# Rescheduling the second token half's output projection and normalisation, staging its attention heads through DRAM during the first down projection, with small reorderings in the FFN

A Trainium2 kernel in Tile, reviewed for correctness before it was run.

## The reference

~~~python
import jax, jax.numpy as jnp
from jax import lax
import numpy as np
D_MODEL = 1024
BATCH = 1
SEQ = 2048
DEPTH = 1
RET_HEADS = 8
RET_HEAD_DIM = 64
RET_WIDTH = RET_HEADS * RET_HEAD_DIM
RET_CHUNK = 128
MLA_HEADS = 8
MLA_NOPE_DIM = 64
MLA_ROPE_DIM = 32
MLA_V_DIM = 64
MLA_Q_RANK = 256
MLA_KV_RANK = 128
MLA_WIDTH = MLA_HEADS * MLA_V_DIM
MIX_WIDTH = RET_WIDTH + MLA_WIDTH
IN_WIDTH = 4 * RET_WIDTH + MLA_Q_RANK + MLA_KV_RANK + MLA_ROPE_DIM
D_FF = 2816
CONV_WIDTH = 3
Q_BLOCK = 128
ROPE_BASE = 10000.0
EPS = 1e-6
kernel_name = "hybrid_retention_mla_convffn"
def rms_norm(x, w):
    xf = x.astype(jnp.float32)
    y = xf * lax.rsqrt(jnp.mean(xf * xf, axis=-1, keepdims=True) + EPS)
    return (y * w.astype(jnp.float32)).astype(x.dtype)
def rope(x, positions):
    d = x.shape[-1]
    inv_freq = ROPE_BASE ** (-jnp.arange(0, d, 2, dtype=jnp.float32) / d)
    ang = positions.astype(jnp.float32)[..., None] * inv_freq
    if x.ndim == 4:
        ang = ang[:, :, None, :]
    cos, sin = jnp.cos(ang), jnp.sin(ang)
    xf = x.astype(jnp.float32)
    x1, x2 = xf[..., : d // 2], xf[..., d // 2:]
    return jnp.concatenate([x1 * cos - x2 * sin, x1 * sin + x2 * cos], axis=-1).astype(x.dtype)
def retention(q, k, v):
    B, S, H, dk = q.shape
    dv = v.shape[-1]
    C = RET_CHUNK
    N = S // C
    log_gamma = jnp.log1p(-jnp.power(2.0, -5.0 - jnp.arange(H, dtype=jnp.float32)))
    qc = q.astype(jnp.float32).reshape(B, N, C, H, dk)
    kc = k.astype(jnp.float32).reshape(B, N, C, H, dk)
    vc = v.astype(jnp.float32).reshape(B, N, C, H, dv)
    idx = jnp.arange(C, dtype=jnp.float32)
    diff = idx[:, None] - idx[None, :]
    decay_mask = jnp.where(diff >= 0, jnp.exp(log_gamma[:, None, None] * jnp.maximum(diff, 0.0)), 0.0)
    scores = jnp.einsum('bnihd,bnjhd->bnhij', qc, kc) * decay_mask
    o_inner = jnp.einsum('bnhij,bnjhe->bnihe', scores, vc)
    zeta = jnp.exp(log_gamma[:, None] * (C - 1.0 - idx))
    chunk_states = jnp.einsum('bnjhd,hj,bnjhe->nbhde', kc, zeta, vc)
    chunk_decay = jnp.exp(log_gamma * C)[None, :, None, None]
    def step(R, s_n):
        return chunk_decay * R + s_n, R
    _, r_prev = lax.scan(step, jnp.zeros((B, H, dk, dv), jnp.float32), chunk_states)
    r_prev = jnp.moveaxis(r_prev, 0, 1)
    xi = jnp.exp(log_gamma[:, None] * (idx + 1.0))
    o_cross = jnp.einsum('bnihd,bnhde,hi->bnihe', qc, r_prev, xi)
    return (o_inner + o_cross).reshape(B, S, H, dv)
def retention_group(q, k, v, g, positions, gn_w):
    B, S, _ = q.shape
    q = rope(q.reshape(B, S, RET_HEADS, RET_HEAD_DIM), positions)
    k = rope(k.reshape(B, S, RET_HEADS, RET_HEAD_DIM), positions) * (RET_HEAD_DIM ** -0.5)
    v = v.reshape(B, S, RET_HEADS, RET_HEAD_DIM)
    o = retention(q, k, v)
    mu = jnp.mean(o, axis=-1, keepdims=True)
    var = jnp.mean(jnp.square(o - mu), axis=-1, keepdims=True)
    o = ((o - mu) * lax.rsqrt(var + EPS)).reshape(B, S, RET_WIDTH) * gn_w.astype(jnp.float32)
    return (jax.nn.silu(g.astype(jnp.float32)) * o).astype(g.dtype)
def mla_group(c_q, c_kv, k_pe, positions, q_norm_w, w_uq, kv_norm_w, w_ukv):
    B, S, _ = c_q.shape
    H = MLA_HEADS
    q = jnp.einsum('bsr,rf->bsf', rms_norm(c_q, q_norm_w), w_uq).reshape(B, S, H, MLA_NOPE_DIM + MLA_ROPE_DIM)
    q_nope = q[..., :MLA_NOPE_DIM]
    q_pe = rope(q[..., MLA_NOPE_DIM:], positions)
    kv = jnp.einsum('bsr,rf->bsf', rms_norm(c_kv, kv_norm_w), w_ukv).reshape(B, S, H, MLA_NOPE_DIM + MLA_V_DIM)
    k_nope = kv[..., :MLA_NOPE_DIM]
    v = kv[..., MLA_NOPE_DIM:]
    k_pe = rope(k_pe, positions)
    scale = (MLA_NOPE_DIM + MLA_ROPE_DIM) ** -0.5
    N = S // Q_BLOCK
    qn_b = jnp.moveaxis(q_nope.reshape(B, N, Q_BLOCK, H, MLA_NOPE_DIM), 1, 0)
    qp_b = jnp.moveaxis(q_pe.reshape(B, N, Q_BLOCK, H, MLA_ROPE_DIM), 1, 0)
    key_pos = jnp.arange(S)
    neg = jnp.finfo(jnp.float32).min
    def block(args):
        qn, qp, blk = args
        s = (jnp.einsum('bqhd,bkhd->bhqk', qn, k_nope)
             + jnp.einsum('bqhr,bkr->bhqk', qp, k_pe)).astype(jnp.float32) * scale
        q_pos = blk * Q_BLOCK + jnp.arange(Q_BLOCK)
        s = jnp.where(key_pos[None, :] <= q_pos[:, None], s, neg)
        p = jax.nn.softmax(s, axis=-1).astype(v.dtype)
        return jnp.einsum('bhqk,bkhd->bqhd', p, v)
    o = lax.map(block, (qn_b, qp_b, jnp.arange(N)))
    return jnp.moveaxis(o, 0, 1).reshape(B, S, MLA_WIDTH)
def conv_ffn(h, w_up, conv_w, conv_b, w_down):
    S = h.shape[1]
    u = jnp.einsum('bsd,df->bsf', h, w_up)
    up = jnp.pad(u, ((0, 0), (CONV_WIDTH - 1, 0), (0, 0)))
    u = conv_b + sum(conv_w[j] * up[:, j:j + S] for j in range(CONV_WIDTH))
    gate, val = u[..., :D_FF], u[..., D_FF:]
    return jnp.einsum('bsf,fd->bsd', jax.nn.silu(gate) * val, w_down)
def setup_inputs(seed: int = 0) -> dict:
    key = jax.random.key(seed)
    ks = jax.random.split(key, 20)
    f32 = jnp.float32
    def nrm(k, shape, fan_in):
        return jax.random.normal(k, shape, f32) * (fan_in ** -0.5)
    def gain(k, shape):
        return 1.0 + 0.02 * jax.random.normal(k, shape, f32)
    x = jax.random.normal(ks[0], (BATCH, SEQ, D_MODEL), f32)
    offset = jax.random.randint(ks[1], (BATCH, 1), 0, 4096, dtype=jnp.int32)
    positions = (offset + jnp.arange(SEQ, dtype=jnp.int32)[None, :]).astype(jnp.int32)
    return {
        "x": x,
        "positions": positions,
        "attn_norm_w": gain(ks[2], (DEPTH, D_MODEL)),
        "w_in": nrm(ks[3], (DEPTH, D_MODEL, IN_WIDTH), D_MODEL),
        "ret_gn_w": gain(ks[4], (DEPTH, RET_WIDTH)),
        "mla_q_norm_w": gain(ks[5], (DEPTH, MLA_Q_RANK)),
        "w_uq": nrm(ks[6], (DEPTH, MLA_Q_RANK, MLA_HEADS * (MLA_NOPE_DIM + MLA_ROPE_DIM)), MLA_Q_RANK),
        "mla_kv_norm_w": gain(ks[7], (DEPTH, MLA_KV_RANK)),
        "w_ukv": nrm(ks[8], (DEPTH, MLA_KV_RANK, MLA_HEADS * (MLA_NOPE_DIM + MLA_V_DIM)), MLA_KV_RANK),
        "w_out": nrm(ks[9], (DEPTH, MIX_WIDTH, D_MODEL), MIX_WIDTH),
        "ffn_norm_w": gain(ks[10], (DEPTH, D_MODEL)),
        "w_up": nrm(ks[11], (DEPTH, D_MODEL, 2 * D_FF), D_MODEL),
        "conv_w": nrm(ks[12], (DEPTH, CONV_WIDTH, 2 * D_FF), CONV_WIDTH),
        "conv_b": 0.01 * jax.random.normal(ks[13], (DEPTH, 2 * D_FF), f32),
        "w_down": nrm(ks[14], (DEPTH, D_FF, D_MODEL), D_FF),
        "final_norm_w": gain(ks[15], (D_MODEL,)),
    }
def reference(x, positions, attn_norm_w, w_in, ret_gn_w, mla_q_norm_w, w_uq, mla_kv_norm_w, w_ukv,
              w_out, ffn_norm_w, w_up, conv_w, conv_b, w_down, final_norm_w):
    splits = np.cumsum([RET_WIDTH, RET_WIDTH, RET_WIDTH, RET_WIDTH, MLA_Q_RANK, MLA_KV_RANK]).tolist()
    for l in range(DEPTH):
        h = rms_norm(x, attn_norm_w[l])
        proj = jnp.einsum('bsd,df->bsf', h, w_in[l])
        r_q, r_k, r_v, r_g, c_q, c_kv, k_pe = jnp.split(proj, splits, axis=-1)
        y_ret = retention_group(r_q, r_k, r_v, r_g, positions, ret_gn_w[l])
        y_mla = mla_group(c_q, c_kv, k_pe, positions, mla_q_norm_w[l], w_uq[l],
                          mla_kv_norm_w[l], w_ukv[l])
        mixed = jnp.concatenate([y_ret, y_mla.astype(y_ret.dtype)], axis=-1)
        x = x + jnp.einsum('bsm,md->bsd', mixed, w_out[l])
        x = x + conv_ffn(rms_norm(x, ffn_norm_w[l]), w_up[l], conv_w[l], conv_b[l], w_down[l])
    return rms_norm(x, final_norm_w)
_drawn_inputs = setup_inputs
def setup_inputs(seed=0):
    import zlib
    import numpy as np
    out = dict(_drawn_inputs(seed))
    spreads = {}
    factors = {'attn_norm_w': 3.02,
     'ret_gn_w': 18.077,
     'mla_q_norm_w': 8.0,
     'mla_kv_norm_w': 8.0,
     'ffn_norm_w': 11.617,
     'conv_b': 22.642,
     'final_norm_w': 8.199}
    for name, (base, spread) in spreads.items():
        noise = np.random.default_rng([zlib.crc32(name.encode()), seed]).standard_normal(out[name].shape)
        drawn = base * np.exp(spread * noise) if base else spread * noise
        out[name] = __import__('jax').numpy.asarray(drawn.astype(out[name].dtype))
    for name, factor in factors.items():
        out[name] = (out[name] * factor).astype(out[name].dtype)
    return out
~~~

## The kernel before

This version passed the check below.

Parts that the change does not touch are left out, as marked.

~~~python
import math
from contextlib import ExitStack
import numpy as np
import concourse.bacc as bacc
import concourse.bass as bass
import concourse.tile as tile
from concourse import mybir
from concourse.bass_utils import run_bass_kernel_spmd
F32 = mybir.dt.float32
F32R = mybir.dt.float32r
I32 = mybir.dt.int32
AF = mybir.ActivationFunctionType
ALU = mybir.AluOpType
AX = mybir.AxisListType.X
PSUM = bass.MemoryType.PSUM
DRAM = bass.MemoryType.DRAM
P = 128
D = 1024
S = 2048
NT = S // P
KC = D // P
HALF = S // 2
TH = HALF // P
H = 8
DFF = 2816
NFB = DFF // P
EPS = 1e-6
MLA_W = 416
ATT_SCALE = 96 ** -0.5
NEG = -1e30
MAGIC = 12582912.0
TWO_PI = 2.0 * math.pi
PI_C = (6.25, 0.03125, 0.00193023681640625, TWO_PI - 6.25 - 0.03125 - 0.00193023681640625)
PI_LO = 3.1415925
RSQRT_MAGIC = 1595932665.0
RSQRT_A, RSQRT_B = 0.703952253, 2.38924456
def f32(ap):
    return ap.bitcast(F32)
AHEAD = 2
RET_SHARE = .91
ATT_SHARE = .6
LEAD = 9
Z1_ORDER = (8, 12, 9, 13, 10, 14, 11, 15)
class Block:
    def __init__(self, ctx, tc, a):
        self.ctx, self.tc, self.nc, self.a = ctx, tc, tc.nc, a
    def split(self, hi, lo, src, hi_eng="act", lo_eng="pool"):
        nc = self.nc
        if hi_eng == "act":
# ... lines 50 to 59 left out
    def load_split(self, src, shape, w=None, lo_eng="pool", raw=None, prepare=None):
        n = math.prod(shape[1:])
        r = (self.raw.tile([P, D], F32, name="raw") if raw is None else raw)[:, :n]
        if w is None:
            w = self.ring.tile([P, 2, D], F32R, name="w")[:, :, :n]
# ... lines 65 to 72 left out
    def rstd(self, pool, ms, tag, mult=1.0, eps=None, more=None):
# ... lines 74 to 76 left out
        v = pool.tile([P, w], F32, name=f"v_{tag}")
        r = pool.tile([P, w], F32, name=f"r_{tag}")
        z = pool.tile([P, w], F32, name=f"z_{tag}")
# ... lines 80 to 94 left out
    def norm(self, xt, wb, dst=None):
        nc = self.nc
        sq = self.c1.tile([P, D], F32, name="hn")
        dst = sq if dst is None else dst
        ss = self.cs.tile([P, 1], F32, name="ss")
# ... lines 100 to 103 left out
    def turn(self, hn, hi, lo, psum, pstag, half):
        nc = self.nc
        tp = psum.tile([P, 4, P], F32, name=pstag)
# ... lines 107 to 111 left out
    def rope_angles(self, t0, tmp):
        nc = self.nc
        ang, k, r = (tmp.tile([P, 2, 4, 32], F32, name=n) for n in ("ang", "sk", "sr"))
# ... lines 115 to 132 left out
    def rope_fm(self, tok, tf, tmp, psum):
        nc = self.nc
        w = tmp.tile([P, 2, P], F32, name="tw")
# ... lines 136 to 142 left out
        tp = psum.tile([P, 4, P], F32, name="tp")
# ... lines 144 to 153 left out
    def stage_1(self, early, late):
        nc, a, tc = self.nc, self.a, self.tc
        e1 = early.enter_context(tc.tile_pool(name="me1", bufs=1))
        e2 = early.enter_context(tc.tile_pool(name="me2", bufs=2))
        e3 = early.enter_context(tc.tile_pool(name="me3", bufs=3))
        c1 = late.enter_context(tc.tile_pool(name="m1", bufs=1, side="right"))
        c2 = late.enter_context(tc.tile_pool(name="m2", bufs=2, side="right"))
        c4 = late.enter_context(tc.tile_pool(name="m4", bufs=6, side="right"))
        ps_t = early.enter_context(tc.tile_pool(name="ps_t", bufs=4, space=PSUM))
        ps_m = late.enter_context(tc.tile_pool(name="ps_m", bufs=4, space=PSUM, side="right"))
        xts, hns, hts, lats, owed = {}, {}, {}, {}, []
        def load_x(pair):
            if 2 * pair < NT:
                x2 = self.ring.tile([P, 2, D], F32, name="w")
                nc.sync.dma_start(x2, a["x"][2 * pair * P:(2 * pair + 2) * P, :].rearrange("(t p) d -> p t d", p=P))
                xts[2 * pair], xts[2 * pair + 1] = x2[:, 0], x2[:, 1]
        def squares(tok, lt, ps):
            ss = e2.tile([P, 3], F32, name="ss")
            if tok < NT:
                hns[tok] = e2.tile([P, D], F32, name="hn")
                nc.scalar.activation(hns[tok], xts[tok], AF.Square, scale=D ** -0.5, accum_out=ss[:, 0:1])
            if ps is not None:
                lat = lats[lt] = e2.tile([P, 416], F32, name="lat")
# ... lines 177 to 191 left out
        def turned(tok, half):
            if tok < NT:
                if half == 0:
                    hts[tok] = e3.tile([P, 2, KC, P], F32R, name="hT")
# ... lines 196 to 200 left out
        def latent(tok, ps, r):
# ... lines 202 to 205 left out
            k1 = e2.tile([P, 2, 16], F32, name="k1")
            k2 = e2.tile([P, 2, 16], F32, name="k2")
# ... lines 208 to 212 left out
        def latent_turned(tok, cT, kp):
            i = tok % 4
            lat = lats.pop(tok)
            tp = ps_t.tile([P, 4, P], F32, name="tp")
# ... lines 217 to 222 left out
        def rows_out(src, dsts, n, copied=False):
            f = src
            if not copied:
                f = c4.tile([P, 512], F32, name="f")
# ... lines 227 to 233 left out
        def q_rows(j, g, cT):
            ps = ps_m.tile([P, 512], F32, name="pm")
# ... lines 236 to 240 left out
        def q_rot(j, sw, g, cT, tf):
            if sw == 0:
                us[j] = c1.tile([P, 2, 512], F32, name="u")
            u = us[j]
            ps = ps_m.tile([P, 512], F32, name="pm")
# ... lines 246 to 252 left out
        def k_rows(j, g, cT):
            ps = ps_m.tile([P, 512], F32, name="pm")
# ... lines 255 to 257 left out
        def v_rows(i, g, cT):
            tok = 4 * g + i
            sl = slice(i * P, (i + 1) * P)
            ps = ps_m.tile([P, 512], F32, name="pm")
# ... lines 262 to 277 left out
        x2 = self.ring.tile([P, 2, D], F32, name="w")
# ... lines 279 to 282 left out
        wb = e1.tile([P, D], F32, name="anw")
        nc.sync.dma_start(wb, a["attn_norm_w"].broadcast_to([P, D]))
        squares(0, None, None)
        spare = self.ring.tile([P, 2, D], F32, name="w")
        W = [self.load_split(a["w_mla"][:, 2 * j:2 * j + 2, :], [P, 2, MLA_W], lo_eng=("pool", "dve")[j % 2],
# ... lines 288 to 294 left out
        lnw = e1.tile([P, 384], F32, name="lnw")
# ... lines 296 to 304 left out
        for tok in range(NT):
            g, i = divmod(tok, 4)
            if i == 0:
                done = group
                cT = c2.tile([P, 2, 3, 512], F32R, name="cT")
                kp = c2.tile([34, 512], F32, name="kp")
                tf = c2.tile([P, 2, 512], F32, name="tf")
# ... lines 312 to 314 left out
            last, ps = ps, ps_m.tile([P, 512], F32, name="pm")
# ... lines 316 to 318 left out
            for part in range(4):
# ... lines 320 to 340 left out
                if tok == 1:
# ... lines 342 to 345 left out
                    if part == 2:
                        wkv = self.load_split(a["w_ukv"], [P, 2, 512], c1.tile([P, 2, D], F32R, name="wkv"))
# ... lines 348 to 371 left out
    def ret_pools(self, ctx):
        tc = self.tc
        self.hp = ctx.enter_context(tc.tile_pool(name="rh", bufs=2))
        self.r1 = ctx.enter_context(tc.tile_pool(name="r1", bufs=1))
        self.r2 = ctx.enter_context(tc.tile_pool(name="r2", bufs=2))
        self.pr_m = ctx.enter_context(tc.tile_pool(name="pr_m", bufs=1, space=PSUM))
        self.pr_x = ctx.enter_context(tc.tile_pool(name="pr_x", bufs=2, space=PSUM))
    def att_pools(self, ctx):
        nc, a, tc = self.nc, self.a, self.tc
        self.kp = ctx.enter_context(tc.tile_pool(name="ak", bufs=5, side="right"))
        self.b1 = b1 = ctx.enter_context(tc.tile_pool(name="a1", bufs=1, side="right"))
        self.b2 = ctx.enter_context(tc.tile_pool(name="a2", bufs=2, side="right"))
        self.b3 = ctx.enter_context(tc.tile_pool(name="a3", bufs=3, side="right"))
        self.pa_m = ctx.enter_context(tc.tile_pool(name="pa_m", bufs=1, space=PSUM, side="right"))
        self.pa_s = ctx.enter_context(tc.tile_pool(name="pa_s", bufs=2, space=PSUM, side="right"))
        self.pa_o = ctx.enter_context(tc.tile_pool(name="pa_o", bufs=1, space=PSUM, side="right"))
        self.unit = b1.tile([P, P], F32R, name="unit")
        nc.scalar.activation(self.unit, self.ident, AF.Copy)
        m = b1.tile([P, 640], F32R, name="mqk")
        r = self.raw.tile([P, D], F32, name="raw")[:, :640]
# ... lines 392 to 394 left out
        self.ones = b1.tile([P, 2], F32R, name="ones")
        nc.vector.memset(f32(self.ones), 1.0)
        self.vts = [b1.tile([P, 4, 160], F32R, name=f"v{i}") for i in range(5)]
# ... lines 398 to 412 left out
    def centred(self, r):
        nc = self.nc
        v = r[:, :, 256:384].rearrange("p k (h d) -> p k h d", d=64)
        m = self.cv.tile([P, 2, 2], F32, name="wm")
# ... lines 417 to 422 left out
    def out_weights(self, kcs):
        for kc in kcs:
            wh, wl = self.load_split(self.a["w_out"][kc * P:(kc + 1) * P, :], [P, D], lo_eng="pool" if kc % 2 else "dve")
            self.Wo[kc] = [(wh[:, dh * 512:(dh + 1) * 512], wl[:, dh * 512:(dh + 1) * 512]) for dh in range(2)]
    def out_weights_att(self, kc):
        r = self.u2.rearrange("p a b -> p (a b)")
        self.nc.sync.dma_start(r, self.a["w_out"][kc * P:(kc + 1) * P, :])
# ... lines 430 to 440 left out
    def ret_stream(self):
        nc, a = self.nc, self.a
        hs, pend = {}, None
        def load(ch):
            if ch < 8 and ch not in hs:
                t = hs[ch] = []
                for tt in range(2):
                    h = self.hp.tile([P, 2, KC, P], F32R, name="h")
# ... lines 449 to 496 left out
    def ret_chunk(self, p, ch, W, hs):
        nc, c1, c2, px = self.nc, self.r1, self.r2, self.pr_x
        mm = nc.tensor.matmul
        qk = c2.tile([P, 2, 4, 64], F32, name="qk")
        vg = c2.tile([P, 2, 256], F32, name="vg")
        V = c2.tile([P, 2, 2, 2, 64], F32R, name="V")
        sg = c2.tile([P, 2, P], F32, name="sg")
        for tt in range(2):
            tok = 2 * ch + tt
            ps = self.pr_m.tile([P, 512], F32, name="pm")
# ... lines 507 to 510 left out
            X = ps[:, 0:256].rearrange("p (h two d) -> p h two d", two=2, d=32)
            t1 = c1.tile([P, 4, 2, 32], F32, name="t1")
            t2 = c1.tile([P, 4, 2, 32], F32, name="t2")
# ... lines 514 to 521 left out
        S = c1.tile([P, 2, 4, 2, 64], F32R, name="S")
        self.split(S[:, :, :, 0, :], S[:, :, :, 1, :], qk, "act", "pool")
        th = c1.tile([P, 2, P], F32, name="th")
        nc.scalar.activation(th, vg[:, :, P:], AF.Tanh, scale=0.5)
        nc.vector.scalar_tensor_tensor(sg, th, 1.0, vg[:, :, P:], op0=ALU.add, op1=ALU.mult)
        vs = c1.tile([P, 2, 2, 64], F32, name="vs")
# ... lines 528 to 531 left out
        tq = px.tile([P, 2, 256], F32, name="x")
        tk = px.tile([P, 2, 256], F32, name="x")
# ... lines 534 to 539 left out
        Q = c1.tile([P, 2, 256], F32R, name="Q")
        K = c1.tile([P, 2, 256], F32R, name="K")
        Qs = c1.tile([P, 2, 256], F32R, name="Qs")
# ... lines 543 to 546 left out
        SC = c1.tile([P, 2, 2, 384], F32R, name="SC")
        for x in range(2):
            ps = px.tile([P, 512], F32, name="x")
# ... lines 550 to 557 left out
        R = self.R[p]
        if ch:
            G = c1.tile([P, 2, 64], F32, name="G")
            Rst = c1.tile([P, 2, 2, 64], F32R, name="Rst")
# ... lines 562 to 564 left out
        o = c2.tile([P, 4, 64], F32, name="o")
        for ib in range(2):
            ps = px.tile([P, 512], F32, name="x")
# ... lines 568 to 582 left out
        if ch < 7:
            pr = px.tile([P, 512], F32, name="x")
# ... lines 585 to 595 left out
        sq = c1.tile([P, 4, 64], F32, name="gsq")
        nc.scalar.activation(sq, o, AF.Square, scale=0.125)
        s2 = c2.tile([P, 4], F32, name="gs2")
# ... lines 599 to 603 left out
        tm = px.tile([P, 2, P], F32, name="x")
        for ib in range(2):
            nc.tensor.transpose(tm[:, ib, :], o[:, 2 * ib:2 * ib + 2, :], self.ident)
        m = c2.tile([P, 2, P], F32, name="m")
# ... lines 608 to 610 left out
    def att_chunk(self, h, c):
        if (h, c) not in self.kv:
            nc = self.nc
            r = self.raw.tile([P, D], F32, name="raw")
# ... lines 615 to 618 left out
            k = self.kp.tile([98, 2, 512], F32R, name="k")
# ... lines 620 to 624 left out
    def att_max(self, h, g):
        nc, b2 = self.nc, self.b2
        q = b2.tile([98, 2, 512], F32R, name="q")
        r = self.raw.tile([P, D], F32, name="raw")
        nc.sync.dma_start(r[0:96, 0:512], self.q_s[h, g])
        self.split(q[0:96, 0], q[0:96, 1], r[0:96, 0:512])
        mx = b2.tile([P, 4, 4], F32, name="mx")
        for i in range(4):
            for c in range(g + 1):
                k, _ = self.att_chunk(h, c)
                w = min(512, (4 * g + i + 1) * P - c * 512)
                N = max(w, 256)
                ps = self.pa_m.tile([P, 512], F32, name="sm")
# ... lines 638 to 643 left out
        nm = b2.tile([P, 4], F32, name="nm")
        nc.vector.tensor_reduce(nm, mx[:, :, :g + 1], axis=AX, op=ALU.max, negate=True)
        n2 = b2.tile([P, 4, 2], F32R, name="n2")
        self.split(n2[:, :, 0], n2[:, :, 1], nm, "dve", "dve")
        yield 1, q
        row = self.pa_m.tile([P, 512], F32, name="sm")
# ... lines 650 to 653 left out
    def att_group(self, h, g, q):
        nc, b2, b3 = self.nc, self.b2, self.b3
        mm = nc.tensor.matmul
        o2 = self.pa_o.tile([P, 512], F32, name="o2")
        o3 = self.pa_o.tile([P, 512], F32, name="o3")
        den = b2.tile([P, 512], F32, name="den")
        nkb = 4 * g + 4
        pcs = {}
        def score(kb):
# ... lines 663 to 666 left out
            ps = self.pa_s.tile([P, 512], F32, name="s")
# ... lines 668 to 673 left out
            pc = b3.tile([P, 2, 512], F32R, name="pc")
            nc.scalar.activation(pc[:, 0, r0:], ps[:, r0:], AF.Exp, scale=ATT_SCALE)
            nc.scalar.activation(ps[:, r0:], ps[:, r0:], AF.Exp, scale=ATT_SCALE)
            nc.vector.tensor_tensor(pc[:, 1, r0:], ps[:, r0:], f32(pc[:, 0, r0:]), op=ALU.subtract)
            hi = f32(pc[:, 0])
            if kb == 1:
                hi0 = f32(pcs[0][0][:, 0])
                nc.gpsimd.tensor_tensor(den[:, r0:], hi0[:, r0:], hi[:, r0:], op=ALU.add)
                if r0:
                    nc.gpsimd.tensor_copy(den[:, :r0], hi0[:, :r0])
            elif kb:
                nc.gpsimd.tensor_tensor(den[:, r0:], den[:, r0:], hi[:, r0:], op=ALU.add)
            pcs[kb] = (pc, v[:, kb % 4, :], r0)
        def value(kb):
            pc, vt, r0 = pcs.pop(kb)
            mm(o2[:, r0:], lhsT=vt[:, 0:P], rhs=pc[:, 0, r0:], start=kb == 0, stop=kb == nkb - 1)
            mm(o3[0:96, r0:], lhsT=vt[:, 64:160], rhs=pc[:, 1, r0:], start=kb == 0, stop=kb == nkb - 1)
        def finish():
            dps = self.pa_m.tile([P, 512], F32, name="sm")
            for j in range(2):
                mm(dps[0:2], lhsT=self.ones, rhs=dn[:, j], start=j == 0, stop=j == 1)
            rd = tl[0:1]
            nc.scalar.activation(rd, dps[0:1], AF.Copy)
            nc.sync.dma_start(self.den_s[g, h].rearrange("i p -> (i p)").unsqueeze(0), rd)
            self.att_done.add((h, g))
            if h == H - 1:
                flat = [d[g].rearrange("h i p -> (h i p)").rearrange("(a x) -> a x", x=32) for d in (self.den_s, self.denl_s, self.rden_s)]
                rc = b2.tile([P, 2, 32], F32, name="rc")
# ... lines 702 to 706 left out
        for kb in range(nkb + AHEAD):
            if kb < nkb:
                score(kb)
            if kb >= AHEAD:
                value(kb - AHEAD)
            if kb == 1 and self.finish:
                self.finish()
                self.finish = None
            yield 650 * (kb < nkb) + 430 * (kb >= AHEAD)
        t = b2.tile([P, 512], F32, name="ot")
        nc.scalar.activation(t, o2, AF.Copy)
        tl = self.b1.tile([P, 512], F32, name="otl")
        nc.scalar.activation(tl[0:96], o3[0:96], AF.Copy)
        nc.gpsimd.tensor_tensor(t[0:64], t[0:64], tl[0:64], op=ALU.add)
        nc.sync.dma_start(self.denl_s[g, h].rearrange("i p -> (i p)").unsqueeze(0), tl[64:65])
        dn = b3.tile([P, 2, 512], F32R, name="pc")
        self.split(dn[:, 0], dn[:, 1], den, "act", "pool")
        rs = slice((h % 2) * 64, (h % 2) * 64 + 64)
        for j in range(2):
# ... lines 726 to 729 left out
    def out_pools(self, ctx):
        nc, a, tc = self.nc, self.a, self.tc
        self.mp = ctx.enter_context(tc.tile_pool(name="cm", bufs=3))
        self.c1 = ctx.enter_context(tc.tile_pool(name="c1", bufs=1))
        self.cs = ctx.enter_context(tc.tile_pool(name="cs", bufs=3))
        self.yp = ctx.enter_context(tc.tile_pool(name="cy", bufs=3))
        self.pu = ctx.enter_context(tc.tile_pool(name="pc_u", bufs=3, space=PSUM))
        self.mx = {}
        self.fnw = self.c1.tile([P, D], F32, name="rowwt")
        nc.sync.dma_start(self.fnw, a["ffn_norm_w"].broadcast_to([P, D]))
    def ret_load(self, t, r, m):
        self.nc.sync.dma_start(r, self.mix_s[t])
        self.split(m[:, 0], m[:, 1], r, "act", "pool")
    def att_load(self, t, r, rd, m):
        nc = self.nc
        nc.sync.dma_start(r, self.mixa_s[t].rearrange("a p k x -> p a k x"))
        for j in range(2):
            src = self.rden_s[t // 4, :, t % 4, :].rearrange("(k two) x -> two k x", two=2)[j:j + 1]
            nc.sync.dma_start(rd[j * 64:(j + 1) * 64], src.broadcast_to([64, 4, P]))
        nc.gpsimd.tensor_tensor(r[:, 0], r[:, 0], r[:, 1], op=ALU.add)
        nc.gpsimd.tensor_tensor(r[:, 0], r[:, 0], rd, op=ALU.mult)
        self.split(m[:, 0], m[:, 1], r[:, 0], "act", "pool")
    def out_load(self, t):
        mx = self.mx[t] = [self.mp.tile([P, 2, 4, P], F32R, name="m") for _ in range(2)]
        self.ret_load(t, self.raw.tile([P, 4, P], F32, name="raw"), mx[0])
        self.att_load(t, self.raw.tile([P, 2, 4, P], F32, name="raw"), self.mp.tile([P, 4, P], F32, name="rd", bufs=1), mx[1])
    def out_mm(self, pss, m, kc, start, stop):
        for dh in range(2):
            wh, wl = self.Wo[kc][dh]
            self.mm3(pss[dh], m[:, 0, kc % 4, :], m[:, 1, kc % 4, :], wh, wl, start, stop)
    def out_add(self, y, pss):
        for dh in range(2):
            ds_ = slice(dh * 512, (dh + 1) * 512)
            self.nc.vector.tensor_tensor(y[:, ds_], pss[dh], y[:, ds_], op=ALU.add)
    def out_tile(self, t):
        nc, mx = self.nc, self.mx.pop(t)
        y = self.yp.tile([P, D], F32, name="y")
        nc.sync.dma_start(y, self.a["x"][t * P:(t + 1) * P, :])
        pss = [self.pu.tile([P, 512], F32, name="u") for _ in range(2)]
        for kc in range(KC):
            self.out_mm(pss, mx[kc // 4], kc, kc == 0, kc == KC - 1)
            if kc < KC - 1:
                yield 1280
        self.out_add(y, pss)
        yield 1280
        hn = self.norm(y, self.fnw)
        self.owed = [(self.y_s[t], y), (self.hn_s[t], hn)]
    def out_stream(self):
        for t in range(TH):
            while (H - 1, t // 4) not in self.att_done:
                yield 0
            if t not in self.mx:
                self.out_load(t)
            for n, c in enumerate(self.out_tile(t)):
                if n == 3:
                    if t < TH - 1 and (H - 1, (t + 1) // 4) in self.att_done:
                        self.out_load(t + 1)
                    self.pay()
# ... lines 788 to 793 left out
    def ffn_pools(self, ctx):
        nc, a, tc = self.nc, self.a, self.tc
        fx = ctx.enter_context(tc.tile_pool(name="fx", bufs=1))
        self.cs = ctx.enter_context(tc.tile_pool(name="fs", bufs=1))
        self.pb = ctx.enter_context(tc.tile_pool(name="pb", bufs=8, space=PSUM))
        self.u = fx.tile([P, 2, 1026], F32, name="u")
        self.u2 = fx.tile([P, 2, 512], F32, name="u2")
        self.p1 = fx.tile([P, 512], F32, name="p1")
        self.cw = fx.tile([P, 2 * NFB, 4], F32, name="cw")
        self.tail = fx.tile([P, NFB, 2, 2], F32, name="tail")
        self.raws = [self.raw.tile([P, D], F32, name="raw") for _ in range(2)] + [fx.tile([P, D], F32, name=f"xr{i}") for i in range(2)]
        nc.sync.dma_start(self.cw, a["conv"])
    def slots(self, n, dtype=F32R):
        r = []
        for _ in range(n):
            w = self.ring.tile([P, 2, D], dtype, name="w")
            r += [w[:, 0], w[:, 1]]
        return r
    def aside_slots(self):
        if self.ms is None:
            self.ms = self.slots(1)
        self.ys, self.fs = self.slots(1, F32), self.slots(2, F32)
    def bank(self):
        return self.pb.tile([P, 512], F32, name="b")
    def slot_split(self, src, n, lo_eng="pool"):
        s = self.order[self.turn_ % len(self.order)]
        self.turn_ += 1
        self.split(s[:, 0:512], s[:, 512:], src, "act", lo_eng)
        return tuple(x.rearrange("p (k f) -> p k f", f=n) for x in (s[:, 0:512], s[:, 512:]))
    def token_forms(self, i, x0, x1):
        nc, F = self.nc, self.F
        b = []
        for x in (x0, x1):
            for half in range(2):
                t = self.bank()
                for k in range(4):
                    kc = 4 * half + k
                    nc.tensor.transpose(t[:, k * P:(k + 1) * P], x[:, kc * P:(kc + 1) * P], self.ident)
                b.append(t)
        b11, b21, b12, b22 = b
        t1, t2, t3, t4 = (self.u.rearrange("p a b -> p (a b)")[:, 4 + k * 512:4 + (k + 1) * 512] for k in range(4))
        sl = slice(i * P, (i + 1) * P)
        def put(n, src, lo_eng):
            self.split(F[:, n, 0, :, sl], F[:, n, 1, :, sl], src.rearrange("p (k x) -> p k x", k=4), "act", lo_eng)
        put(0, b11, "dve")
        nc.vector.tensor_copy(t4, b11)
        nc.scalar.activation(t3, b12, AF.Copy)
        nc.vector.tensor_tensor(t1, b12, t4, op=ALU.subtract)
        nc.vector.tensor_tensor(t2, b22, t1, op=ALU.subtract)
        put(1, t2, "pool")
        nc.vector.tensor_tensor(t3, b22, t3, op=ALU.subtract)
        put(6, t3, "pool")
        put(4, t1, "pool")
        nc.vector.tensor_tensor(t4, b21, t2, op=ALU.subtract)
        put(2, t4, "pool")
        put(3, b22, "dve")
        put(5, b21, "dve")
    def half_0_forms(self):
        nc, hn = self.nc, self.fs
        def rows(i):
            for j in range(2):
                nc.sync.dma_start(hn[2 * (i % 2) + j], self.hn_s[4 * j + i])
        for t in (8, 9):
            self.z0_load(t)
        rows(0)
        rows(1)
        for i in range(4):
            self.token_forms(i, hn[2 * (i % 2)], hn[2 * (i % 2) + 1])
            if i < 2:
                rows(i + 2)
            if i == 0:
                self.up_load(0)
            for t in (8 + 2 * i, 9 + 2 * i):
                m, y = self.ms[t % 2].rearrange("p (a k x) -> p a k x", a=2, k=4), self.ys[t % 2]
                pss = [self.bank() for _ in range(2)]
                for kc in range(4):
                    self.out_mm(pss, m, kc, kc == 0, kc == 3)
                self.out_add(y, pss)
                nc.sync.dma_start(self.y_s[t], y)
                if t + 2 < NT:
                    self.z0_load(t + 2)
        self.up_start(0)
    def z0_load(self, t):
        m, r = self.ms[t % 2].rearrange("p (a k x) -> p a k x", a=2, k=4), self.raws[t % 2][:, 0:512].rearrange("p (k x) -> p k x", k=4)
        self.ret_load(t, r, m)
        self.nc.sync.dma_start(self.ys[t % 2], self.a["x"][t * P:(t + 1) * P, :])
    def z1_load(self, n, r=None):
        t = Z1_ORDER[n]
        r = (self.raws[n % 2] if r is None else r).rearrange("p (a k x) -> p a k x", a=2, k=4)
        self.att_load(t, r, self.p1.rearrange("p (k x) -> p k x", k=4), self.ms[n % 2].rearrange("p (a k x) -> p a k x", a=2, k=4))
    def z1_early(self, n):
        if n == 2 * NFB - 3:
            self.nc.sync.dma_start(self.u2.rearrange("p a b -> p (a b)"), self.a["ffn_norm_w"].broadcast_to([P, D]))
            self.ms = self.slots(1)
        if n >= 2 * NFB - 2:
            k = n - (2 * NFB - 2)
            self.z1_load(k, self.u.rearrange("p a b -> p (a b)")[:, k * D:(k + 1) * D])
    def half_1_forms(self):
        nc, hn, fnw = self.nc, self.fs, self.u2.rearrange("p a b -> p (a b)")
        for n in range(2):
            nc.sync.dma_start(self.ys[n], self.y_s[Z1_ORDER[n]])
        self.pay()
        for n, t in enumerate(Z1_ORDER):
            m, y = self.ms[n % 2].rearrange("p (a k x) -> p a k x", a=2, k=4), self.ys[n % 2]
            pss = [self.bank() for _ in range(2)]
            for kc in range(4, 8):
                self.out_mm(pss, m, kc, kc == 4, kc == 7)
            if n + 2 < TH:
                self.z1_load(n + 2)
            self.out_add(y, pss)
            h, ss = hn[n % 4], self.cs.tile([P, 1], F32, name="ss")
            nc.scalar.activation(h, y, AF.Square, scale=D ** -0.5, accum_out=ss)
            nc.sync.dma_start(self.y_s[t], y)
            r = self.rstd(self.cs, ss, "n")
            nc.vector.scalar_tensor_tensor(h, y, r, fnw, op0=ALU.mult, op1=ALU.mult)
            if n + 2 < TH:
                nc.sync.dma_start(self.ys[n % 2], self.y_s[Z1_ORDER[n + 2]])
            if n == 1:
                self.up_load(0)
            if n in (3, 5):
                self.token_forms(n // 2 - 1, hn[(n - 3) % 4], hn[(n - 2) % 4])
        self.up_start(1, 1)
        self.token_forms(2, hn[0], hn[1])
        for _ in range(3):
            next(self.prep)
        self.token_forms(3, hn[2], hn[3])
    def up_load(self, fb):
        if fb < NFB:
            for j in range(2):
                self.nc.sync.dma_start(self.raws[(2 * fb + j + 2) % 4], self.a["w_up"][j * NFB + fb].rearrange("p k f -> p (k f)"))
    def up_start(self, half, lead=None):
        self.order, self.turn_, self.prep = self.slots(6), 0, self.all_forms(half)
        for _ in range(LEAD if lead is None else lead):
            next(self.prep)
    def all_forms(self, half):
# ... lines 929 to 934 left out
    def weight_forms(self):
        nc, a = self.nc, self.a
        t1, t2 = (self.fs[0][:, k * 512:(k + 1) * 512] for k in range(2))
        sub = lambda o, x, y: nc.gpsimd.tensor_tensor(o, x, y, op=ALU.subtract)
        W = self.W = {}
        def raw(fb, j, k):
            return self.raws[(2 * fb + j + 2) % 4][:, k * 512:(k + 1) * 512]
        def put(fb, n, src):
            W[fb, n] = self.slot_split(src, P)
        for fb in range(NFB):
            self.up_load(fb + 1)
            g0, g1, v0, v1 = (raw(fb, j, k) for j in range(2) for k in range(2))
            put(fb, 0, g0)
            yield
            nc.gpsimd.tensor_tensor(t1, v0, v1, op=ALU.add)
            sub(t2, t1, g0)
            put(fb, 1, t2)
# ... lines 952 to 964 left out
    def up(self, half):
        nc, u, F, p1 = self.nc, self.u, self.F, self.p1
        ag, av = self.fs[2], self.fs[3]
        u2, u3 = self.u2[:, 0], self.u2[:, 1]
        prep = self.prep
# ... lines 970 to 972 left out
        def product(fb, n):
            ps = self.bank()
            wh, wl = self.W.pop((fb, n))
            for kc in range(4):
                self.mm3(ps, wh[:, kc, :], wl[:, kc, :], F[:, n, 0, kc, :], F[:, n, 1, kc, :], kc == 0, kc == 3)
            next(prep, None)
            return ps
        def add(out, ps, x):
            nc.vector.tensor_tensor(out, ps, x, op=ALU.add)
        def conv(acc, fb, j):
            w0, w1, w2, b = (self.cw[:, j * NFB + fb, k:k + 1] for k in range(4))
            x = u[:, j]
            nc.scalar.activation(acc, x[:, 2:1026], AF.Identity, scale=w2, bias=b)
            nc.vector.scalar_tensor_tensor(acc, x[:, 1:1025], w1, acc, op0=ALU.mult, op1=ALU.add)
            nc.vector.scalar_tensor_tensor(acc, x[:, 0:1024], w0, acc, op0=ALU.mult, op1=ALU.add)
# ... lines 988 to 990 left out
        for fb in range(NFB):
            nc.scalar.activation(p1, product(fb, 0), AF.Copy)
            add(u2, product(fb, 1), p1)
            add(u3, product(fb, 6), u2)
            if owed:
# ... lines 996 to 1002 left out
            conv(av, fb, 1)
            add(u[:, 0, 514:], product(fb, 3), u2)
            add(u[:, 0, 2:514], product(fb, 5), p1)
            conv(ag, fb, 0)
            if half == 0:
                nc.vector.tensor_copy(self.tail[:, fb], u[:, :, 1024:])
            th = u[:, 0, 2:]
            nc.scalar.activation(th, ag, AF.Tanh, scale=0.5)
            nc.vector.scalar_tensor_tensor(ag, th, 1.0, ag, op0=ALU.add, op1=ALU.mult)
            nc.vector.scalar_tensor_tensor(ag, ag, 0.5, av, op0=ALU.mult, op1=ALU.mult)
            owed = (self.g_s[half, fb], ag)
        nc.sync.dma_start(*owed)
    def down_load(self, n):
        if n < 2 * NFB:
            q, fb = divmod(n, NFB)
            self.nc.sync.dma_start(self.raws[n % 2], self.a["w_down"][fb * P:(fb + 1) * P, :])
            self.nc.sync.dma_start(self.raws[2 + n % 2][:, 0:512], self.g_s[self.half, fb][:, q * 512:(q + 1) * 512])
    def down_begin(self, half):
        self.half, self.rows = half, {}
# ... lines 1022 to 1024 left out
    def down_prepare(self, n):
        if n < 2 * NFB:
            if n == 2 * NFB - 6 and self.half == 0:
                self.order, self.turn_ = self.order[6:], 0
            w = self.raws[n % 2]
            r = self.rows[n] = [self.slot_split(self.raws[2 + n % 2][:, 0:512], P, "dve")]
            yield
            for dh in range(2):
# ... lines 1033 to 1035 left out
    def down(self, half, ctx):
        nc, a = self.nc, self.a
        yp = ctx.enter_context(self.tc.tile_pool(name="dy", bufs=5, side="right"))
        d1 = ctx.enter_context(self.tc.tile_pool(name="d1", bufs=2, side="right"))
        onw = d1.tile([P, D], F32, name="rowwt", bufs=1)
        nc.sync.dma_start(onw, a["final_norm_w"].broadcast_to([P, D]))
        def finish(t, y, pss):
            for dh in range(2):
                ds_ = slice(dh * 512, (dh + 1) * 512)
                nc.vector.tensor_tensor(y[:, ds_], pss[dh], y[:, ds_], op=ALU.add)
        def close(t, y):
            ss = self.cs.tile([P, 2], F32, name="ss2")
            sq = d1.tile([P, 512], F32, name="sq")
            for dh in range(2):
                nc.scalar.activation(sq, y[:, dh * 512:(dh + 1) * 512], AF.Square, scale=D ** -0.5, accum_out=ss[:, dh:dh + 1])
            y0, y1 = y[:, 0:512], y[:, 512:]
            nc.gpsimd.tensor_tensor(y0, y0, onw[:, 0:512], op=ALU.mult)
            r = self.rstd(self.cs, ss[:, 0:1], "n", more=ss[:, 1:2])
            nc.scalar.activation(y0, y0, AF.Copy, scale=r)
            nc.vector.scalar_tensor_tensor(y1, y1, r, onw[:, 512:], op0=ALU.mult, op1=ALU.mult)
            self.owed.append((a["out"][t * P:(t + 1) * P, :], y))
        def block(n, t):
            q, fb = divmod(n, NFB)
            (gh, gl), *wd = self.rows[n]
            for dh in range(2):
                wh, wl = (x[:, 0, :] for x in wd[dh])
                self.mm3(banks[t][dh], gh[:, t, :], gl[:, t, :], wh, wl, fb == 0, fb == NFB - 1)
        def prepare(n):
            for _ in self.down_prepare(n):
# ... lines 1065 to 1067 left out
        for q in range(2):
            t0 = half * TH + q * 4
            banks = [[self.bank() for _ in range(2)] for _ in range(4)]
            last = 4 if half and q else 1
            for fb in range(NFB - last):
                n = q * NFB + fb
                if fb == 2:
                    self.pay()
                if fb == NFB - 5:
                    ys = []
                    for t in range(4):
                        ys.append(yp.tile([P, D], F32, name="y"))
                        nc.sync.dma_start(ys[t], self.y_s[t0 + t])
                for t in range(4):
                    block(n, t)
                prepare(n + 2)
                if half == 0 and q:
                    if NFB - 6 <= fb < NFB - 2:
                        self.out_weights_att(fb - NFB + 10)
                    self.z1_early(n)
            for k in range(last - 2):
                prepare(2 * NFB - last + 2 + k)
            for t in range(4):
                for n in range((q + 1) * NFB - last, (q + 1) * NFB):
                    block(n, t)
                finish(t0 + t, ys[t], banks[t])
                if half and q:
                    close(t0 + t, ys[t])
                    self.pay()
            if not (half and q):
                prepare((q + 1) * NFB + 1)
                if half == 0 and q:
                    self.z1_early(2 * NFB - 1)
                for t in range(4):
                    close(t0 + t, ys[t])
    def run(self):
        tc, ctx = self.tc, self.ctx
        dp = ctx.enter_context(tc.tile_pool(name="scratch", bufs=1, space=DRAM))
        self.hT_s = dp.tile([NT, P, 2, KC, P], F32R, name="hT_s")
        self.q_s = dp.tile([H, 4, 96, 512], F32, name="q_s")
        self.k_s = dp.tile([H, 4, 64, 512], F32, name="k_s")
        self.kpe_s = dp.tile([4, 34, 512], F32, name="kpe_s")
        self.v_s = dp.tile([S, H * 64], F32, name="v_s")
        self.mix_s = dp.tile([NT, P, 4, P], F32, name="mix_s")
        self.mixa_s = dp.tile([NT, 2, P, 4, P], F32, name="mixa_s")
        self.rden_s = dp.tile([4, H, 4, P], F32, name="rden_s")
        self.y_s = dp.tile([NT, P, D], F32, name="y_s")
        self.hn_s = dp.tile([TH, P, D], F32, name="hn_s")
        self.g_s = dp.tile([2, NFB, P, HALF], F32, name="g_s")
        self.den_s = dp.tile([4, H, 4, P], F32, name="den_s")
        self.denl_s = dp.tile([4, H, 4, P], F32, name="denl_s")
        c0 = ctx.enter_context(tc.tile_pool(name="c0", bufs=1))
        self.ident = c0.tile([P, P], F32, name="ident")
        self.ring = ctx.enter_context(tc.tile_pool(name="ring", bufs=8))
        self.raw = ctx.enter_context(tc.tile_pool(name="raw", bufs=2))
        self.Wr, self.Wo, self.owed, self.ms = {}, {}, [], None
        with ExitStack() as keep, ExitStack() as right:
            c = keep.enter_context(tc.tile_pool(name="cst", bufs=1))
            self.fr = c.tile([P, 32], F32, name="fr")
            self.pt = c.tile([P, NT], F32, name="pt")
            self.pt_i = c.tile([P, NT], I32, name="pt_i")
            self.cosT = c.tile([P, NT, 32], F32, name="cos_tm")
            self.sgnT = c.tile([P, NT, 64], F32, name="sgn_tm")
            self.gam = c.tile([P, 2, 4, 2], F32, name="gam")
            self.eps = c.tile([P, 4, 4], F32, name="eps")
            self.gst = c.tile([P, 4, 2], F32, name="gst")
            self.gnw = c.tile([P, 4], F32, name="gnw")
            self.mask = c.tile([P, 256], F32, name="mask")
            self.R = [c.tile([P, 2, 64], F32, name=f"R{p}") for p in range(4)]
            self.cv = keep.enter_context(tc.tile_pool(name="cv", bufs=2))
# ... lines 1138 to 1160 left out
        for half in range(2):
            with ExitStack() as forms:
                self.F = forms.enter_context(tc.tile_pool(name="tf", bufs=1, side="right")).tile([P, 7, 2, 4, 512], F32R, name="F")
                self.aside_slots()
                (self.half_1_forms if half else self.half_0_forms)()
                self.ms = None
                self.up(half)
            with ExitStack() as d:
# ... lines 1169 to 1219 left out
def kernel(**inputs):
    arrays = host_arrays(**inputs)
    nc = bacc.Bacc("TRN2", target_bir_lowering=False, num_devices=1)
    a = {n: nc.dram_tensor(f"in_{n}", v.shape, mybir.dt.from_np(v.dtype), kind="ExternalInput").ap() for n, v in arrays.items()}
    a["out"] = nc.dram_tensor("out", (S, D), F32, kind="ExternalOutput").ap()
# ... lines 1225 to 1229 left out
~~~

## The change

The change hides work that used to sit between the two FFN halves. While the first down projection runs, the attention heads of tiles 8 to 15 are summed and divided by the softmax denominators in the idle `fs` buffers. The results are parked in a new DRAM scratch `mixn_s`, so `z1_load` only loads and splits them. `half_0_forms` and `half_1_forms` interleave projection tiles, transforms and the RMS scaling so that one tile's matmuls cover another's vector work, and the last FFN block of `up` runs its gate convolution first.

~~~diff
--- before.py
+++ after.py
@@ -739,16 +739,20 @@
         nc.sync.dma_start(self.fnw, a["ffn_norm_w"].broadcast_to([P, D]))
     def ret_load(self, t, r, m):
         self.nc.sync.dma_start(r, self.mix_s[t])
         self.split(m[:, 0], m[:, 1], r, "act", "pool")
-    def att_load(self, t, r, rd, m):
+    def heads_in(self, t, r, rd):
         nc = self.nc
         nc.sync.dma_start(r, self.mixa_s[t].rearrange("a p k x -> p a k x"))
         for j in range(2):
             src = self.rden_s[t // 4, :, t % 4, :].rearrange("(k two) x -> two k x", two=2)[j:j + 1]
             nc.sync.dma_start(rd[j * 64:(j + 1) * 64], src.broadcast_to([64, 4, P]))
-        nc.gpsimd.tensor_tensor(r[:, 0], r[:, 0], r[:, 1], op=ALU.add)
-        nc.gpsimd.tensor_tensor(r[:, 0], r[:, 0], rd, op=ALU.mult)
+    def heads_sum(self, r, rd):
+        self.nc.gpsimd.tensor_tensor(r[:, 0], r[:, 0], r[:, 1], op=ALU.add)
+        self.nc.gpsimd.tensor_tensor(r[:, 0], r[:, 0], rd, op=ALU.mult)
+    def att_load(self, t, r, rd, m):
+        self.heads_in(t, r, rd)
+        self.heads_sum(r, rd)
         self.split(m[:, 0], m[:, 1], r[:, 0], "act", "pool")
     def out_load(self, t):
         mx = self.mx[t] = [self.mp.tile([P, 2, 4, P], F32R, name="m") for _ in range(2)]
         self.ret_load(t, self.raw.tile([P, 4, P], F32, name="raw"), mx[0])
@@ -852,68 +856,90 @@
         nc, hn = self.nc, self.fs
         def rows(i):
             for j in range(2):
                 nc.sync.dma_start(hn[2 * (i % 2) + j], self.hn_s[4 * j + i])
+        def tile_out(t):
+            m, y = self.ms[t % 2].rearrange("p (a k x) -> p a k x", a=2, k=4), self.ys[t % 2]
+            pss = [self.bank() for _ in range(2)]
+            for kc in range(4):
+                self.out_mm(pss, m, kc, kc == 0, kc == 3)
+            self.out_add(y, pss)
+            nc.sync.dma_start(self.y_s[t], y)
+            if t + 2 < NT:
+                self.z0_load(t + 2)
         for t in (8, 9):
             self.z0_load(t)
         rows(0)
         rows(1)
+        tile_out(8)
         for i in range(4):
+            if i:
+                tile_out(9 + 2 * i - 1)
+            tile_out(9 + 2 * i) if i < 3 else None
             self.token_forms(i, hn[2 * (i % 2)], hn[2 * (i % 2) + 1])
             if i < 2:
                 rows(i + 2)
             if i == 0:
                 self.up_load(0)
-            for t in (8 + 2 * i, 9 + 2 * i):
-                m, y = self.ms[t % 2].rearrange("p (a k x) -> p a k x", a=2, k=4), self.ys[t % 2]
-                pss = [self.bank() for _ in range(2)]
-                for kc in range(4):
-                    self.out_mm(pss, m, kc, kc == 0, kc == 3)
-                self.out_add(y, pss)
-                nc.sync.dma_start(self.y_s[t], y)
-                if t + 2 < NT:
-                    self.z0_load(t + 2)
+        tile_out(15)
         self.up_start(0)
     def z0_load(self, t):
         m, r = self.ms[t % 2].rearrange("p (a k x) -> p a k x", a=2, k=4), self.raws[t % 2][:, 0:512].rearrange("p (k x) -> p k x", k=4)
         self.ret_load(t, r, m)
         self.nc.sync.dma_start(self.ys[t % 2], self.a["x"][t * P:(t + 1) * P, :])
-    def z1_load(self, n, r=None):
+    def heads_load(self, n):
         t = Z1_ORDER[n]
-        r = (self.raws[n % 2] if r is None else r).rearrange("p (a k x) -> p a k x", a=2, k=4)
-        self.att_load(t, r, self.p1.rearrange("p (k x) -> p k x", k=4), self.ms[n % 2].rearrange("p (a k x) -> p a k x", a=2, k=4))
+        self.hr = self.fs[n % 2].rearrange("p (a k x) -> p a k x", a=2, k=4)
+        self.hd = self.fs[2 + n % 2].rearrange("p (a k x) -> p a k x", a=2, k=4)[:, 0]
+        self.heads_in(t, self.hr, self.hd)
+    def heads_store(self, n):
+        self.heads_sum(self.hr, self.hd)
+        self.nc.sync.dma_start(self.mixn_s[n], self.hr[:, 0])
+    def z1_load(self, n):
+        r = (self.raws[n % 2][:, 0:512] if n > 1 else self.u.rearrange("p a b -> p (a b)")[:, n * 512:(n + 1) * 512]).rearrange("p (k x) -> p k x", k=4)
+        m = self.ms[n % 2].rearrange("p (a k x) -> p a k x", a=2, k=4)
+        self.nc.sync.dma_start(r, self.mixn_s[n])
+        self.split(m[:, 0], m[:, 1], r, "act", "pool")
     def z1_early(self, n):
+        if n % 4 == 2 and n < 4 * TH:
+            self.heads_load(n // 4)
+        if n % 4 == 1 and 4 < n < 4 * TH + 4:
+            self.heads_store(n // 4 - 1)
         if n == 2 * NFB - 3:
             self.nc.sync.dma_start(self.u2.rearrange("p a b -> p (a b)"), self.a["ffn_norm_w"].broadcast_to([P, D]))
             self.ms = self.slots(1)
         if n >= 2 * NFB - 2:
-            k = n - (2 * NFB - 2)
-            self.z1_load(k, self.u.rearrange("p a b -> p (a b)")[:, k * D:(k + 1) * D])
+            self.z1_load(n - (2 * NFB - 2))
     def half_1_forms(self):
         nc, hn, fnw = self.nc, self.fs, self.u2.rearrange("p a b -> p (a b)")
         for n in range(2):
             nc.sync.dma_start(self.ys[n], self.y_s[Z1_ORDER[n]])
+        self.up_load(0)
         self.pay()
+        ss = {}
+        def scaled(n):
+            t = Z1_ORDER[n]
+            r = self.rstd(self.cs, ss.pop(n), "n")
+            nc.vector.scalar_tensor_tensor(hn[n % 4], self.ys[n % 2], r, fnw, op0=ALU.mult, op1=ALU.mult)
+            nc.sync.dma_start(self.y_s[t], self.ys[n % 2])
+            if n + 2 < TH:
+                nc.sync.dma_start(self.ys[n % 2], self.y_s[Z1_ORDER[n + 2]])
         for n, t in enumerate(Z1_ORDER):
             m, y = self.ms[n % 2].rearrange("p (a k x) -> p a k x", a=2, k=4), self.ys[n % 2]
             pss = [self.bank() for _ in range(2)]
             for kc in range(4, 8):
                 self.out_mm(pss, m, kc, kc == 4, kc == 7)
             if n + 2 < TH:
                 self.z1_load(n + 2)
+            if n:
+                scaled(n - 1)
             self.out_add(y, pss)
-            h, ss = hn[n % 4], self.cs.tile([P, 1], F32, name="ss")
-            nc.scalar.activation(h, y, AF.Square, scale=D ** -0.5, accum_out=ss)
-            nc.sync.dma_start(self.y_s[t], y)
-            r = self.rstd(self.cs, ss, "n")
-            nc.vector.scalar_tensor_tensor(h, y, r, fnw, op0=ALU.mult, op1=ALU.mult)
-            if n + 2 < TH:
-                nc.sync.dma_start(self.ys[n % 2], self.y_s[Z1_ORDER[n + 2]])
-            if n == 1:
-                self.up_load(0)
+            ss[n] = self.cs.tile([P, 1], F32, name=f"ss{n % 2}")
+            nc.scalar.activation(hn[n % 4], y, AF.Square, scale=D ** -0.5, accum_out=ss[n])
             if n in (3, 5):
                 self.token_forms(n // 2 - 1, hn[(n - 3) % 4], hn[(n - 2) % 4])
         self.up_start(1, 1)
+        scaled(TH - 1)
         self.token_forms(2, hn[0], hn[1])
         for _ in range(3):
             next(self.prep)
         self.token_forms(3, hn[2], hn[3])
@@ -999,12 +1025,15 @@
                 nc.vector.tensor_copy(u[:, :, 0:2], self.tail[:, fb])
             add(u[:, 1, 514:], ps, u3)
             add(u2, ps, u2)
             add(u[:, 1, 2:514], product(fb, 2), u3)
-            conv(av, fb, 1)
+            if fb < NFB - 1:
+                conv(av, fb, 1)
             add(u[:, 0, 514:], product(fb, 3), u2)
             add(u[:, 0, 2:514], product(fb, 5), p1)
             conv(ag, fb, 0)
+            if fb == NFB - 1:
+                conv(av, fb, 1)
             if half == 0:
                 nc.vector.tensor_copy(self.tail[:, fb], u[:, :, 1024:])
             th = u[:, 0, 2:]
             nc.scalar.activation(th, ag, AF.Tanh, scale=0.5)
@@ -1080,10 +1109,10 @@
                         nc.sync.dma_start(ys[t], self.y_s[t0 + t])
                 for t in range(4):
                     block(n, t)
                 prepare(n + 2)
-                if half == 0 and q:
-                    if NFB - 6 <= fb < NFB - 2:
+                if half == 0:
+                    if q and NFB - 6 <= fb < NFB - 2:
                         self.out_weights_att(fb - NFB + 10)
                     self.z1_early(n)
             for k in range(last - 2):
                 prepare(2 * NFB - last + 2 + k)
@@ -1095,10 +1124,10 @@
                     close(t0 + t, ys[t])
                     self.pay()
             if not (half and q):
                 prepare((q + 1) * NFB + 1)
-                if half == 0 and q:
-                    self.z1_early(2 * NFB - 1)
+                if half == 0:
+                    self.z1_early((q + 1) * NFB - 1)
                 for t in range(4):
                     close(t0 + t, ys[t])
     def run(self):
         tc, ctx = self.tc, self.ctx
@@ -1111,8 +1140,9 @@
         self.mix_s = dp.tile([NT, P, 4, P], F32, name="mix_s")
         self.mixa_s = dp.tile([NT, 2, P, 4, P], F32, name="mixa_s")
         self.rden_s = dp.tile([4, H, 4, P], F32, name="rden_s")
         self.y_s = dp.tile([NT, P, D], F32, name="y_s")
+        self.mixn_s = dp.tile([TH, P, 4, P], F32, name="mixn_s")
         self.hn_s = dp.tile([TH, P, D], F32, name="hn_s")
         self.g_s = dp.tile([2, NFB, P, HALF], F32, name="g_s")
         self.den_s = dp.tile([4, H, 4, P], F32, name="den_s")
         self.denl_s = dp.tile([4, H, 4, P], F32, name="denl_s")
~~~

## The check

The check is the build for the chip, then a run in the instruction-level simulator with its race detector on. The run must end, and the outputs must be finite and agree with the reference within bounds. The ways it can end:

A. it passes
B. a data race: two accesses to the same memory (SBUF, PSUM or DRAM) that nothing orders, a PSUM bank conflict among them
C. a semaphore race: a wait that different increments can meet, or an increment or clear that is not ordered with a wait and can change what the wait sees
D. deadlock or hang: instructions wait on each other for ever, whether the build finds the cycle, the simulator stops, or the run times out
E. NaN or inf turns up in an output or on the way
F. wrong values: finite, but they differ from the reference by more than the check allows
G. a read of memory that was never written or still holds another tile's data, or an access out of bounds
H. the build refuses the kernel: no space, an operand or instruction that the hardware rules do not allow, or a check of the builder such as low-precision accumulation
I. the chip stops the program with an error

## The review, before the run

**Head staging against `fs`.** `z1_early` now runs for every n from 0 to 43. The loops give 0..20 and 22..42, and `self.z1_early((q + 1) * NFB - 1)` gives 21 and 43.
- Loads fire at n = 2, 6, …, 30, so k = 0..7.
- Stores fire at n = 5, 9, …, 33, where `n // 4 - 1` is also 0..7.
- Load k+1 comes at 4k+6, after store k at 4k+5, so `self.hr` and `self.hd` still name the right tile.
- n = 41 and n = 42 satisfy the residues but fail the bounds.

`fs` was last used in `up` as `t1`, `t2`, `ag` and `av`. The final `nc.sync.dma_start(*owed)` reads `ag`, and Tile orders the later write behind it.

**Ring slots (8).** In the first down, `order` holds 6 and `fs` holds 2. `Wo[4..7]` and `ms` need 5 slots from n = 38. Trimming `self.order[6:]` at `down_prepare(38)`, called at n = 36, frees 3 tiles. `fs` must supply the other 2, and its last use is now the store at n = 33. That is still ahead of n = 38, so no slot cycle forms. In the second half, `ys` and `fs` take the 3 remaining `order` tiles.

**`mixn_s`.** It is written at index n for tile `Z1_ORDER[n]` and read at the same n. The shape `[TH, P, 4, P]` matches `hr[:, 0]`. Every store precedes its load, and it is a tracked DRAM tile. `mixa_s` and `rden_s` for groups 2 and 3 come from attention, whose PSUM pools must be closed before the 8-bank `pb` pool opens.

**`half_1_forms`, trip by trip.**
- `scaled(n-1)` runs in trip n before `out_add(n)`. It stores `ys[(n-1)%2]`, then refills it with `Z1_ORDER[n+1]`, which trip n+1 uses.
- `token_forms(0, hn[0], hn[1])` at n = 3 follows `scaled(0)` and `scaled(1)`.
- `token_forms(1, hn[2], hn[3])` at n = 5 follows `scaled(2)` at n = 3 and `scaled(3)` at n = 4.
- Squares into `hn[0]` at n = 4 and `hn[2]` at n = 6 come after the transposes that read them.
- The tags `ss0` and `ss1` have one buffer each. `ss[0]` is consumed at n = 1, before `ss0` is written again at n = 2.

**`up_start(1, 1)` before `scaled(7)`.** The `ys` tile is now alive when the new `order` begins. The visible first step of `weight_forms` fills only `order[0]`, while `Wo[4..7]` and `ms` have given up five slots. `fs[0]` becomes `t1` and `t2` only at the later steps, after `token_forms(2, hn[0], hn[1])`.

**`raws` and `u`.** `up_load(0)` fills `raws[2]` and `raws[3]`, while `z1_load` uses `raws[0]` and `raws[1]`, so moving it up is safe. `z1_load(0)` and `z1_load(1)` use 1024 columns of `u`, idle during down.

**`half_0_forms`.** Tiles run 8, 9, 10, 11, 12, 13, 14, 15, each once. Each refills its own parity with t+2. `rows(i + 2)` still follows `token_forms(i)`.

**`up`.** In the last block `conv(av, fb, 1)` reads `u[:, 1]`. Neither the gate adds nor the Tanh into `u[:, 0, 2:]` touches it.

**PSUM.** No bank is held longer than before in a way that matters: two per output tile, four per `token_forms`, eight in `pb`.

**Numerics.** The heads make an exact fp32 round trip through DRAM, and no operation changes.

**Space, the least trusted place.** Bytes per partition: ring 65536, `raw` 8192, `F` 114688, the `fx` tiles about 23616, `ident` 512. Six small tiles at 32 bytes add 192, for about 212736. The Trainium skill's page "SBUF — State Buffer" leaves about 208 KiB usable, about 212,800. The second `ss` tag costs about 32 bytes of a margin of only about 100, so it should fit.

Chances: A 88, B 2, C 1, D 2, E 1, F 2, G 1, H 3, I 0.

Forecast: A

## The result

The version passed the check. It also gave the right result on a Trainium2 chip.

## An earlier try

An earlier version of this change produced NaN or inf:

~~~text
NonfiniteError: mixn_s_66 has 65536 nan elements, 100%
~~~

From that version to this one:

~~~diff
--- before.py
+++ after.py
@@ -889,19 +889,19 @@
     def heads_load(self, n):
         t = Z1_ORDER[n]
         self.hr = self.fs[n % 2].rearrange("p (a k x) -> p a k x", a=2, k=4)
         self.hd = self.fs[2 + n % 2].rearrange("p (a k x) -> p a k x", a=2, k=4)[:, 0]
         self.heads_in(t, self.hr, self.hd)
     def heads_store(self, n):
         self.heads_sum(self.hr, self.hd)
         self.nc.sync.dma_start(self.mixn_s[n], self.hr[:, 0])
     def z1_load(self, n):
-        r = self.u.rearrange("p a b -> p (a b)")[:, n % 4 * 512:(n % 4 + 1) * 512].rearrange("p (k x) -> p k x", k=4)
+        r = (self.raws[n % 2][:, 0:512] if n > 1 else self.u.rearrange("p a b -> p (a b)")[:, n * 512:(n + 1) * 512]).rearrange("p (k x) -> p k x", k=4)
         m = self.ms[n % 2].rearrange("p (a k x) -> p a k x", a=2, k=4)
         self.nc.sync.dma_start(r, self.mixn_s[n])
         self.split(m[:, 0], m[:, 1], r, "act", "pool")
     def z1_early(self, n):
         if n % 4 == 2 and n < 4 * TH:
             self.heads_load(n // 4)
         if n % 4 == 1 and 4 < n < 4 * TH + 4:
             self.heads_store(n // 4 - 1)
         if n == 2 * NFB - 3:
@@ -1104,35 +1104,35 @@
                     self.pay()
                 if fb == NFB - 5:
                     ys = []
                     for t in range(4):
                         ys.append(yp.tile([P, D], F32, name="y"))
                         nc.sync.dma_start(ys[t], self.y_s[t0 + t])
                 for t in range(4):
                     block(n, t)
                 prepare(n + 2)
-                if half == 0 and q:
-                    if NFB - 6 <= fb < NFB - 2:
+                if half == 0:
+                    if q and NFB - 6 <= fb < NFB - 2:
                         self.out_weights_att(fb - NFB + 10)
                     self.z1_early(n)
             for k in range(last - 2):
                 prepare(2 * NFB - last + 2 + k)
             for t in range(4):
                 for n in range((q + 1) * NFB - last, (q + 1) * NFB):
                     block(n, t)
                 finish(t0 + t, ys[t], banks[t])
                 if half and q:
                     close(t0 + t, ys[t])
                     self.pay()
             if not (half and q):
                 prepare((q + 1) * NFB + 1)
-                if half == 0 and q:
-                    self.z1_early(2 * NFB - 1)
+                if half == 0:
+                    self.z1_early((q + 1) * NFB - 1)
                 for t in range(4):
                     close(t0 + t, ys[t])
     def run(self):
         tc, ctx = self.tc, self.ctx
         dp = ctx.enter_context(tc.tile_pool(name="scratch", bufs=1, space=DRAM))
         self.hT_s = dp.tile([NT, P, 2, KC, P], F32R, name="hT_s")
         self.q_s = dp.tile([H, 4, 96, 512], F32, name="q_s")
         self.k_s = dp.tile([H, 4, 64, 512], F32, name="k_s")
         self.kpe_s = dp.tile([4, 34, 512], F32, name="kpe_s")
~~~

## Which parts matter

Each of these was run through the same check:

- the change without its part at lines 856 to 874 (from `for t in (8, 9):`) of the kernel before: passed the check
- the change without its part at lines 880 to 890 (from `def z1_load(self, n, r=None):`) of the kernel before: passed the check
- the change without its part at lines 895 to 916 (from `self.pay()`) of the kernel before: passed the check

## Why

**Every staged entry is written before it is read.** The first half's down projection has `last` equal to 1, so the loop `for fb in range(NFB - last)` gives n = 0..20 for q = 0 and n = 22..42 for q = 1. The call `self.z1_early((q + 1) * NFB - 1)` adds 21 and 43. `heads_load` fires at 2, 6, …, 30 and `heads_store` at 5, 9, …, 33, each covering 0..7. The first read, `z1_load(0)`, comes at n = 42.

**The earlier try shows the slip.** It had `if half == 0 and q:`, so `z1_early` ran only for n = 22..43. Loads then fired at 22, 26 and 30, and stores at 25, 29 and 33. Only entries 5, 6 and 7 of `mixn_s` were written, and entries 0 to 4 held the simulator's NaN fill. The message reports 65536 NaN elements, 100%; 128 × 4 × 128 is 65536, exactly one entry. `z1_load(0)` is the first read of an unwritten entry in code order, but the message names no index.

The call after the loop matters as much as the gate inside it. At n = 21 it performs `heads_store(4)`. Had that call kept its `q` condition while the loop was corrected, entry 4 alone would have stayed unwritten, and `z1_load(4)` would have read it (not run).

**One pair of names carries each tile.** `self.hr` and `self.hd` hold only the latest load. Store k at 4k+5 precedes load k+1 at 4k+6. For every tile but the last, a store placed one to four trips later would sum the next tile into the wrong entry, with finite wrong values (not run).

**`fs` leaves the ring in time.** `order` and `fs` fill the 8 slots during the first down projection. The trim `self.order[6:]` releases three tiles; `fs` supplies the other two for `Wo[4..7]` and `ms`. The last use of `fs`, the store at n = 33, comes in code order before the out-weight loads at n = 38 to 41. A later last use of `fs` could put its holder behind the tile that waits for its slot (not run).

**`half_1_forms` keeps rows whole.** `scaled(n - 1)` refills `ys[(n - 1) % 2]` only after its store, and the next trip uses it. `token_forms(0, …)` and `token_forms(1, …)` read `hn` rows whose `scaled` calls have already been issued. `self.up_start(1, 1)` takes one step, which, by the printed `weight_forms` (`all_forms` is left out), writes only `order[0]` among the ring tiles. A second step would write `t1` in `fs[0]`, which is `hn[0]`, before `token_forms(2, hn[0], hn[1])` reads it, and would give finite wrong values (not run).

**The smaller reorderings are independent.** In the last block, `conv(av, fb, 1)` reads `u[:, 1]`, while the gate adds and the Tanh write `u[:, 0]`. `half_0_forms` still projects tiles 8 to 15 once each.

The runs with the `half_0_forms`, staging or `half_1_forms` part left out each passed. None of the three props up another: the old direct `z1_load` still works with the new `half_1_forms`.

**Not settled.** The step from the earlier try also moved `z1_load` from `u` to `raws` for n > 1. No run separates that edit from the gate; the NaN is fully explained by the gate. The early `up_load(0)` and the conv order were not shown run alone. The exact SBUF margin is unknown beyond the fact that the build accepted it.

## On a chip

A simulator pass alone may leave open whether back-to-back GpSimd instructions see each other's results; the Trainium skill's page "GPSIMD Engine Reference" says consecutive ones are no barrier between cores. The two operations in `heads_sum` work on the same partitions, so of the first one's output each core reads only what it wrote itself; the other operands come from DMAs. The version also gave the right result on a Trainium2 chip; nothing shown says how many chip runs stand behind that.

## The review in hindsight

The forecast was right. The deciding step was the count "The loops give 0..20 and 22..42, and `self.z1_early((q + 1) * NFB - 1)` gives 21 and 43", followed by listing every load and store. The earlier try failed on precisely that count, with the first 22 trips missing.

The ring paragraph was also sound: it found the last use of `fs` at n = 33 and the first demand for its slots from n = 38.

Two places were weaker. The PSUM paragraph gives the right counts and says that no bank is held longer "in a way that matters", but it gives no reason for that.

The review also named SBUF space as the place of least trust. The margin of about 100 bytes was worth checking, but the trip gate that fills `mixn_s` was the more fragile line: one missing call at n = 21 would have left entry 4 unwritten.

## What to carry to other kernels

When work is spread over an existing loop by a residue of the trip number, list every trip on which the hook is really called, including calls after the loop and conditions around it, and match the writes to the reads index by index. A float scratch tile in DRAM that is read where no trip wrote it shows up in the simulator as NaN over the whole slice. The element count in the message can be compared with one slice: a match points to a missing entry.
